# A change to a kernel

A Trainium2 kernel in Tile for eight cores. Each change is traced through the code before it is run; then its result is given, and at the end why.

## The inputs

From the reference program:

~~~python
D_MODEL = 2048
BATCH = 1
SEQ = 256
DEPTH = 1
CHUNK = 64
M_WIDTH = D_MODEL // 2
R_WIDTH = D_MODEL - M_WIDTH
M_HEADS = 4
M_HEAD_DIM = M_WIDTH // M_HEADS
R_BLOCKS = 8
R_BLOCK_DIM = R_WIDTH // R_BLOCKS
CONV_WIDTH = 4
LRU_C = 8.0
N_GROUPS = 4
EXPERTS_PER_GROUP = 8
N_EXPERTS = N_GROUPS * EXPERTS_PER_GROUP
TOP_K = 2
D_EXPERT = D_MODEL // 4
MOE_BLOCK = 128
EPS = 1e-6
IN_SPLITS = [M_WIDTH, M_WIDTH, M_WIDTH, M_WIDTH, M_HEADS, M_HEADS, R_WIDTH, R_WIDTH]
IN_WIDTH = sum(IN_SPLITS)
kernel_name = 'hybrid_mlstm_rglru_hmoe_block'
_first_inputs = setup_float32
_narrow_inputs = setup_float32
~~~

The reference program's inputs, by name, type and shape, before any split over the cores:

~~~text
x: bfloat16 [1, 256, 2048]
c: bfloat16 [1, 2048]
w_ada: bfloat16 [1, 2048, 12288]
b_ada: bfloat16 [1, 12288]
w_in: bfloat16 [1, 2048, 6152]
b_gates: bfloat16 [1, 8]
conv_qk: bfloat16 [1, 4, 2048]
mh_norm_g: bfloat16 [1, 1024]
lru_conv_w: bfloat16 [1, 4, 1024]
lru_conv_b: bfloat16 [1, 1024]
w_lru_a: bfloat16 [1, 8, 128, 128]
b_lru_a: bfloat16 [1, 1024]
w_lru_x: bfloat16 [1, 8, 128, 128]
b_lru_x: bfloat16 [1, 1024]
lru_lambda: bfloat16 [1, 1024]
lru_norm_g: bfloat16 [1, 1024]
w_out: bfloat16 [1, 2048, 2048]
w_group: bfloat16 [1, 2048, 4]
b_group: bfloat16 [1, 4]
w_router: bfloat16 [1, 2048, 32]
b_router: bfloat16 [1, 32]
w_e_gate: bfloat16 [1, 32, 2048, 512]
w_e_up: bfloat16 [1, 32, 2048, 512]
w_e_down: bfloat16 [1, 32, 512, 2048]
final_g: bfloat16 [2048]
~~~

## The kernel

This version passes the check below. Parts that the changes do not touch are left out, as marked.

~~~python
import numpy as np
from contextlib import ExitStack
from concourse import bass, mybir
BF = mybir.dt.bfloat16
F32 = mybir.dt.float32
I32 = mybir.dt.int32
OP = mybir.AluOpType
AF = mybir.ActivationFunctionType
AX = mybir.AxisListType
A4 = ("core_a", "core_b")
A8 = ("core_a", "core_b", "hbm")
ALL = [list(range(8))]
EPS = 1e-6
LN64 = 4.1588830833596715
def input_shard_spec():
    return {
        "mh_norm_g": (None, A4),
        "lru_conv_w": (None, None, A4),
        "lru_conv_b": (None, A4),
        "b_lru_a": (None, A4),
        "b_lru_x": (None, A4),
        "lru_lambda": (None, A4),
# ... lines 23 to 30 left out
def kernel(tc, ins, outs):
    nc = tc.nc
    V, S, G, T, Y = nc.vector, nc.scalar, nc.gpsimd, nc.tensor, nc.sync
    tab = np.zeros((8, 16), np.float32)
    for r in range(8):
        tab[r, r] = 1.0
        tab[r, 8 + r // 2] = 1.0
    sel_tab = nc.inline_tensor(tab)
    pid = nc.partition_id()
    h4 = pid // 2
    par = pid % 2
    with tc.sbuf_pool(name="cst", bufs=1) as cst, tc.sbuf_pool(name="wring", bufs=11) as wring, \
            tc.sbuf_pool(name="big", bufs=3) as big, tc.sbuf_pool(name="sm", bufs=2) as sm, \
            tc.psum_pool(name="pa", bufs=4) as pa, tc.psum_pool(name="pb", bufs=4) as pb:
        def bank(pool=pb):
            return pool.tile([128, 512], F32, name="bank")
        def wtile():
            return wring.tile([128, 4096], BF, name="w")
        def bigt(dt=BF):
            return big.tile([128, 4096], BF, name="bigt")
        ag1 = cst.tile([128, 8, 4], F32, name="ag1")
        agh = cst.tile([128, 8, 38], F32, name="agh")
        yall = cst.tile([128, 8, 2, 256], BF, name="yall")
        x1all = cst.tile([128, 8, 2, 256], BF, name="x1all")
        lgall = cst.tile([128, 8, 2, 37], F32, name="lgall")
        rs = yall
        fin = x1all
        fss = cst.tile([128, 8, 2], F32, name="fss")
        stream = []
        def dep(inst, other, sync=False):
            tc.add_manual_dep(inst.ins, other.ins.name, mybir.DependencyInfo(mybir.DependencyClass.Sync if sync else mybir.DependencyClass.NoSync, mybir.DependencyReason.DATA), reason="order")
        def bulk1(out, in_, **kw):
            d = Y.dma_start(out=out, in_=in_, **kw)
            if len(stream) >= 4:
                dep(d, stream[-4], True)
            stream.append(d)
        def bulk(out, in_, split, **kw):
            for q in range(4):
                if split == 1 and out.shape[1] == 2:
                    o, i = out[:, q // 2, (q % 2) * 1024:(q % 2 + 1) * 1024], in_[:, q // 2, (q % 2) * 1024:(q % 2 + 1) * 1024]
                else:
                    w = out.shape[1] // 4
                    o, i = out[:, q * w:(q + 1) * w], in_[:, q * w:(q + 1) * w]
                bulk1(o, i, **kw)
        def table(name, after):
            p = S.preload_act_table_set(name)
            if after is not None:
                dep(p, after)
            return p
        cT = cst.tile([128, 16], BF, name="cT")
        Y.dma_start(out=cT[:], in_=ins["c"][0].rearrange("(p a) -> p a", a=16))
        prow = cst.tile([14, 256], BF, name="prow")
        cq = ins["conv_qk"][0].rearrange("j (g c) -> j g c", g=2)
        Y.dma_start(out=prow[0:4, :], in_=cq[:, 0, bass.ds(h4 * 256, 256)])
        x_sb = big.tile([128, 2, 2048], BF, name="bigt")
        xv = ins["x"][0].rearrange("(t p) c -> p t c", p=128)
        Y.dma_start(out=x_sb[:, 0], in_=xv[:, 0])
        Y.dma_start(out=x_sb[:, 1], in_=xv[:, 1])
        idf = cst.tile([128, 128], F32, name="idf")
        G.memset(idf[:], 0.0)
        G.affine_select(out=idf[:], in_=idf[:], compare_op=OP.not_equal, fill=1.0, base=0, pattern=[[-1, 128]], channel_multiplier=1)
        brow = cst.tile([6, 256], BF, name="brow")
        G.dma_start(out=brow[:], in_=ins["b_ada"][0].rearrange("(s r c) -> s r c", s=6, r=8)[:, bass.ds(pid, 1), :].rearrange("s r c -> s (r c)"))
        G.dma_start(out=prow[4:8, :], in_=cq[:, 1, bass.ds(h4 * 256, 256)])
        for i, n in enumerate(["mh_norm_g", "lru_conv_b", "b_lru_a", "b_lru_x", "lru_lambda", "lru_norm_g"]):
            G.dma_start(out=prow[8 + i:9 + i, :], in_=ins[n][:])
        G.dma_start(out=prow[0:4, :], in_=ins["lru_conv_w"][0], cond=par > 0)
        wav = ins["w_ada"][0].rearrange("(p a) (s r c) -> p a s r c", p=128, s=6, r=8)
        wada = {}
        def load_ada(s):
            t = wtile()
            v = t[:].rearrange("p (a c) -> p a c", c=256)
            bulk(v, wav[:, :, s, bass.ds(pid, 1), :].rearrange("p a r c -> p a (r c)"), 8)
            wada[s] = v
        load_ada(1)
        load_ada(0)
        wr = cst.tile([128, 2, 36], BF, name="wr")
        bg = cst.tile([1, 8], BF, name="bg")
        brt = cst.tile([1, 36], BF, name="brt")
        fgb = cst.tile([128, 256], BF, name="fgb")
        wlr = cst.tile([128, 2, 2, 128], BF, name="wlr")
        oh = cst.tile([128, 16], F32, name="oh")
        xsh = cst.tile([128, 2, 256], BF, name="xsh")
        wiv = ins["w_in"][0].rearrange("(a p) c -> p a c", p=128)
        c0 = par * 4104
        def load_in(c, cond=None):
            t = wtile()
            v = t[:].rearrange("p (a c) -> p a c", c=256)
            kw = {} if cond is None else dict(cond=cond)
            bulk(v, wiv[:, :, bass.ds(c, 256)], 8, **kw)
            return v
# ... lines 122 to 124 left out
        wg = cst.tile([128, 16, 8], BF, name="wg")
        Y.dma_start(out=wg[:], in_=wiv[:, :, 4096:4104])
        G.dma_start(out=oh[:], in_=sel_tab[bass.ds(pid, 1), :].rearrange("o c -> (o c)").partition_broadcast(128))
        G.dma_start(out=bg[:], in_=ins["b_gates"][:])
        Y.dma_start(out=wlr[:, 0], in_=ins["w_lru_a"][0].rearrange("n c d -> c n d"), cond=par > 0)
        Y.dma_start(out=wlr[:, 1], in_=ins["w_lru_x"][0].rearrange("n c d -> c n d"), cond=par > 0)
        wC = load_in(h4 * 256 + 2048, evn)
        wD = load_in(h4 * 256 + 3072, evn)
        Y.dma_start(out=xsh[:], in_=xv[:, :, bass.ds(pid * 256, 256)])
        G.dma_start(out=wr[:, :, 0:4], in_=ins["w_group"][0].rearrange("(i p) c -> p i c", p=128))
        G.dma_start(out=wr[:, :, 4:36], in_=ins["w_router"][0].rearrange("(i p) c -> p i c", p=128))
        G.dma_start(out=brt[:, 0:4], in_=ins["b_group"][:])
        G.dma_start(out=brt[:, 4:36], in_=ins["b_router"][:])
# ... lines 138 to 144 left out
        Y.dma_start(out=fgb[:], in_=ins["final_g"][:].partition_broadcast(128))
        wex = []
        ev = [ins[n][0].rearrange("(g r) a b -> g r a b", r=8) for n in ("w_e_gate", "w_e_up", "w_e_down")]
        for j in range(4):
            tl = []
            for k in range(3):
                src = ev[k][j, bass.ds(pid, 1)].rearrange("r a b -> (r a) b").rearrange("(a p) f -> p a f", p=128)
                n = 8 if k < 2 else 2
                for q in range(2):
                    t = wtile()
                    v = t[:].rearrange("p (a f) -> p a f", a=n)
                    bulk(v, src[:, q * n:(q + 1) * n, :], n // 2)
                    tl.append(v)
            wex.append(tl)
        idb = cst.tile([128, 128], BF, name="idb")
        V.tensor_copy(idb[:], idf[:])
        onef = cst.tile([128, 128], F32, name="onef")
        V.memset(onef[:], 1.0)
        oneb = cst.tile([128, 256], BF, name="oneb")
        V.memset(oneb[:], 1.0)
        e6 = cst.tile([6, 6, 2], BF, name="e6")
        V.memset(e6[:], 0.0)
        V.tensor_copy(e6[:, :, 0], idf[0:6, 0:6])
        upf = cst.tile([128, 128], F32, name="upf")
        G.affine_select(out=upf[:], in_=onef[:], compare_op=OP.is_ge, fill=0.0, base=0, pattern=[[1, 128]], channel_multiplier=-1)
        sub = cst.tile([128, 128], BF, name="sub")
        G.affine_select(out=sub[:], in_=oneb[:, 0:128], compare_op=OP.is_gt, fill=0.0, base=0, pattern=[[1, 128]], channel_multiplier=-1)
        neg = cst.tile([128, 128], F32, name="neg")
        V.tensor_scalar(neg[:], upf[:], -1e30, 1e30, OP.mult, OP.add)
        iot = cst.tile([128, 256], BF, name="iot")
        G.iota(iot[:], pattern=[[1, 256]], base=1, channel_multiplier=0, allow_small_or_imprecise_dtypes=True)
        epst = cst.tile([128, 3], F32, name="epst")
# ... lines 177 to 180 left out
        def rsq(out, ssum, scale, tb=None):
            i = S.activation(out, ssum, AF.Ln, bias=eps, scale=scale)
            if tb is not None:
                dep(i, tb)
            return S.activation(out, out, AF.Exp, scale=-0.5)
        with tc.collective(replica_groups=ALL, sems=11, shared_outs=[ag1[:], agh[:], yall[:], x1all[:], lgall[:], fss[:]]) as cc:
            ct = sm.tile([128, 16], F32, name="ct")
# ... lines 188 to 191 left out
            cs = sm.tile([128, 16], F32, name="cs")
            V.tensor_tensor(cs[:], ct[:], cT[:], OP.mult)
            chl = cst.tile([128, 16, 2], BF, name="chl")
            V.tensor_copy(chl[:, :, 0], cs[:])
            V.tensor_tensor(chl[:, :, 1], cs[:], chl[:, :, 0], OP.subtract)
            mod = cst.tile([128, 6, 2], F32, name="mod")
# ... lines 198 to 210 left out
            ss = cst.tile([128, 3], F32, name="ss")
            rst = cst.tile([128, 2], F32, name="rst")
            sq = big.tile([128, 2, 2048], BF, name="bigt")
# ... lines 214 to 242 left out
            my1 = cst.tile([128, 4], F32, name="my1")
# ... lines 244 to 248 left out
            pc = cst.tile([128, 2, 14], F32, name="pc")
# ... lines 250 to 260 left out
            dg = mx.tile([128, 2, 2, 4, 128], BF, name="dg")
# ... lines 262 to 265 left out
            rawA = mx.tile([128, 2, 259], BF, name="rawA")
            rawB = mx.tile([128, 2, 259], BF, name="rawB")
# ... lines 268 to 278 left out
            ls = cst.tile([128, 2], F32, name="ls")
            lab = sm.tile([128, 2], F32, name="lab")
# ... lines 281 to 299 left out
            def conv(k, raw, p, after=None):
                for i in range(2):
                    for j in range(4):
                        m = T.matmul(p[:, i * 256:(i + 1) * 256], dg[:, k, i, j, :], raw[:, i, j:j + 256], start=(j == 0), stop=(j == 3))
                        if after is not None:
                            dep(m, after)
                            after = None
                return m
# ... lines 308 to 315 left out
            ysend = cst.tile([128, 2, 256], BF, name="ysend")
            gm = mx.tile([128, 2, 2, 4], F32, name="gm")
            V.tensor_tensor(gm[:].rearrange("p t k c -> p (t k) c"), gp[:, 0:16].rearrange("p (t c) -> p t c", c=4),
                            oh[:, 8:12].unsqueeze(1).broadcast_to([128, 4, 4]), OP.mult)
            gif = mx.tile([128, 2, 2], F32, name="gif")
            V.tensor_reduce(gif[:].rearrange("p t k -> p (t k)"), gm[:].rearrange("p t k c -> p (t k) c"), AX.X, OP.add)
            ig, fg = gif[:, :, 0], gif[:, :, 1]
            lf = mx.tile([128, 2], F32, name="lf")
            ab = mx.tile([128, 2], F32, name="ab")
# ... lines 325 to 330 left out
            lfb = mx.tile([128, 2, 128], F32, name="lfb")
# ... lines 332 to 334 left out
            def cums(after):
                dep(T.matmul(fp[:, 0:1], upf[:], lf[:, 0:1], start=True, stop=True), after)
                T.matmul(fp[:, 1:2], onef[:], lf[:, 0:1], start=True, stop=False)
                T.matmul(fp[:, 1:2], upf[:], lf[:, 1:2], start=False, stop=True)
                T.matmul(fp[:, 256:384], lfb[:, 0], upf[:], start=True, stop=True)
                T.matmul(fp[:, 384:512], lfb[:, 0], onef[:], start=True, stop=False)
                return T.matmul(fp[:, 384:512], lfb[:, 1], upf[:], start=False, stop=True)
            m = inproj(wB, rawB, m, cums)
            xr = mx.tile([128, 2, 256], F32, name="xr")
            xrb = mx.tile([128, 2, 256], BF, name="xrb")
# ... lines 345 to 347 left out
            ac = mx.tile([128, 2], F32, name="ac")
            V.tensor_tensor(ac[:], ig, fp[:, 0:2], OP.subtract)
            acb = mx.tile([128, 2], F32, name="acb")
            V.tensor_scalar(acb[:], ac[:], -LN64, None, OP.add)
            dgA = mx.tile([128, 2, 128], F32, name="dgA")
            for t in range(2):
                V.tensor_scalar(dgA[:, t], idf[:], ac[:, t:t + 1], None, OP.mult)
            wrf = cst.tile([128, 2, 36], F32, name="wrf")
            G.tensor_copy(wrf[:], wr[:])
            b8 = cst.tile([1, 36], F32, name="b8")
            G.tensor_scalar(b8[:], brt[:], 0.125, None, OP.mult)
            with tc.If(evn) as cnd:
# ... lines 360 to 362 left out
                zer = mx.tile([128, 256], F32, name="zer")
                V.memset(zer[:], 0.0)
                M = mx.tile([128, 256], F32, name="M")
                V.tensor_tensor_scan(M[:], ap[:, 0:256], zer[:], 0.0, OP.max, OP.max)
                X = mx.tile([128, 3, 128], F32, name="X")
# ... lines 368 to 370 left out
                E = mx.tile([128, 3, 128], F32, name="E")
                dep(S.activation(E[:, 0:2], X[:, 0:2], AF.Exp, bias=acb[:, 0:1], scale=-1.0), tb)
                S.activation(E[:, 2], X[:, 2], AF.Exp, bias=acb[:, 1:2], scale=-1.0)
                emb = mx.tile([128, 256], F32, name="emb")
# ... lines 375 to 379 left out
                for k, p in enumerate((cvA, cvB)):
                    th = mx.tile([128, 512], F32, name=f"th{k}")
                    lastk = S.activation(th[:], p[:], AF.Tanh, scale=0.5)
                    dep(lastk, tb)
                    qt = mx.tile([128, 2, 256], BF, name=f"qk{k}")
# ... lines 385 to 387 left out
                va = mx.tile([128, 2, 256], BF, name="va")
# ... lines 389 to 402 left out
                P = mx.tile([128, 3, 128], BF, name="P")
                V.tensor_tensor(P[:].rearrange("p a c -> p (a c)"), sp[:, 0:384], E[:].rearrange("p a c -> p (a c)"), OP.mult)
                og = mx.tile([128, 2, 256], F32, name="og")
                gh = mx.tile([128, 2], F32, name="gh")
                V.tensor_scalar(gh[:], pc[:, :, 8], 0.5, None, OP.mult)
                def oproj(i, lo, hi, p, after):
                    for a in range(lo, hi):
                        m = T.matmul(p[:, 0:256], wD[:, a, i * 128:(i + 1) * 128], hnT[:, a], start=(a == 0), stop=(a == 15))
                        if after is not None:
                            dep(m, after)
                            after = None
                    return m
# ... lines 415 to 420 left out
                den = mx.tile([128, 256], F32, name="den")
                d2 = mx.tile([128, 256], BF, name="d2")
# ... lines 423 to 428 left out
                nsq = mx.tile([128, 2, 256], BF, name="nsq")
# ... lines 430 to 443 left out
                ng = mx.tile([128, 2, 256], F32, name="nog")
# ... lines 445 to 457 left out
            with cnd.Else():
                hb = mx.tile([128, 2, 2], F32, name="hb")
# ... lines 460 to 462 left out
                for k in range(2):
                    p = bank()
                    tt = mx.tile([128, 2, 256], F32, name=f"tg{k}")
# ... lines 466 to 472 left out
                aa = mx.tile([128, 2, 256], F32, name="og")
# ... lines 474 to 476 left out
                ge = mx.tile([128, 2, 256], F32, name="th0")
                gq = mx.tile([128, 2, 256], F32, name="th1")
                V.scalar_tensor_tensor(gq[:], gr, 0.044715, gr, OP.mult, OP.mult)
                V.scalar_tensor_tensor(gq[:], gq[:], 1.0, gr, OP.add, OP.mult)
                tl_ = mx.tile([128, 2, 256], F32, name="tl")
# ... lines 482 to 498 left out
                ysq = mx.tile([128, 2, 256], BF, name="nsq")
                sp = bank()
                rr = mx.tile([128, 2, 256], F32, name="nog")
# ... lines 502 to 512 left out
            lt = lts.enter_context(tc.sbuf_pool(name="lt", bufs=2, reuse_waits="tile"))
            inc = cc.remote_dma_broadcast_einops(yall[:], ysend[:], remote_sem=cc.sems[1], repeat="R p i c -> S p R i c")
            lastT = adaln([3])
            payh = cst.tile([128, 38], F32, name="payh")
            shb = lt.tile([128, 2, 128], F32, name="shb2", bufs=1)
# ... lines 518 to 527 left out
            sc2 = cst.tile([128, 2], F32, name="sc2")
            V.tensor_scalar(sc2[:], mod[:, 4, :], 1.0, None, OP.add)
            wsc = cst.tile([128, 2, 36], F32, name="wsc")
# ... lines 531 to 533 left out
            xshT = cst.tile([128, 2, 256], F32, name="xshT")
# ... lines 535 to 547 left out
            x1T = cst.tile([128, 2, 256], F32, name="x1T")
            x1b = cst.tile([128, 2, 256], BF, name="x1b")
            sqT = lt.tile([128, 2, 256], F32, name="sqT", bufs=1)
            xsT = lt.tile([128, 2, 256], BF, name="xsT", bufs=1)
            pay = cst.tile([128, 2, 37], F32, name="pay")
# ... lines 553 to 589 left out
            def nxt():
                rot[0] += 1
                return P8[5 + rot[0] % 3]
            cc.wait_inc(cc.sems[2], inch, acquire=[agh[:]])
            lb = lt.tile([128, 36], F32, name="lb", bufs=1)
            V.tensor_reduce(lb[:], agh[:, :, 2:38].rearrange("p r c -> p c r"), AX.X, OP.add)
            cc.wait_inc(cc.sems[4], incl, acquire=[lgall[:]])
            lg = lt.tile([128, 2, 37], F32, name="lg", bufs=1)
            V.tensor_reduce(lg[:].rearrange("p t c -> p (t c)"), lgall[:].rearrange("p r t c -> p (t c) r"), AX.X, OP.add)
            r2 = cst.tile([128, 2], F32, name="r2")
            rsq(r2[:], lg[:, :, 36], 1.0 / 2048, tbr)
            L = lt.tile([128, 2, 36], F32, name="L", bufs=1)
            for t in range(2):
                V.scalar_tensor_tensor(L[:, t], lg[:, t, 0:36], r2[:, t:t + 1], lb[:], OP.mult, OP.add)
            gx = lt.tile([128, 2], F32, name="gx", bufs=1)
            V.tensor_reduce(gx[:], L[:, :, 0:4], AX.X, OP.max)
            ge = lt.tile([128, 2, 4], F32, name="gexp", bufs=1)
            V.tensor_tensor(ge[:], L[:, :, 0:4], gx[:].unsqueeze(2).broadcast_to([128, 2, 4]), OP.subtract)
            pen = lt.tile([128, 2, 4], F32, name="pen", bufs=1)
            V.tensor_scalar(pen[:], ge[:], 0.0, -1e30, OP.is_lt, OP.mult)
            S.activation(ge[:], ge[:], AF.Exp)
            Lm = lt.tile([128, 2, 4, 8], F32, name="Lm", bufs=1)
            for t in range(2):
                V.tensor_tensor(Lm[:, t], L[:, t, 4:36].rearrange("p (g e) -> p g e", g=4), pen[:, t].unsqueeze(2).broadcast_to([128, 4, 8]), OP.add)
            m8 = lt.tile([128, 2, 8], F32, name="m8", bufs=1)
            for t in range(2):
                V.max(m8[:, t], Lm[:, t].rearrange("p g e -> p (g e)"))
            sel = lt.tile([128, 2, 32], F32, name="sel", bufs=1)
            ms = lt.tile([128, 2, 4], F32, name="ms", bufs=1)
            msb = lt.tile([128, 2, 4], BF, name="msb", bufs=1)
            tmp = lt.tile([128, 8, 8], F32, name="tmp", bufs=1)
            tmp2 = lt.tile([128, 8, 8], F32, name="tmp2", bufs=1)
            ohv = oh[:, 0:8].unsqueeze(1).broadcast_to([128, 4, 8])
            for t in range(2):
                lv = Lm[:, t].rearrange("p g e -> p (g e)")
                V.tensor_scalar(sel[:, t], lv, m8[:, t, 1:2], None, OP.is_ge)
                V.tensor_tensor(tmp2[:, 4 * t:4 * t + 4], sel[:, t].rearrange("p (g e) -> p g e", g=4), ohv, OP.mult)
            V.tensor_reduce(ms[:].rearrange("p t g -> p (t g)"), tmp2[:], AX.X, OP.add)
            V.tensor_copy(msb[:], ms[:])
            pp = nxt()
            T.matmul(pp[:, 0:4], sub[:], msb[:, 0], start=True, stop=True)
            T.matmul(pp[:, 4:8], oneb[:, 0:128], msb[:, 0], start=True, stop=False)
            T.matmul(pp[:, 4:8], sub[:], msb[:, 1], start=False, stop=True)
            T.matmul(pp[:, 8:12], oneb[:, 0:128], msb[:, 0], start=True, stop=False)
            T.matmul(pp[:, 8:12], oneb[:, 0:128], msb[:, 1], start=False, stop=True)
            ci = cst.tile([1, 4], I32, name="ci")
            V.tensor_scalar(ci[:], pp[0:1, 8:12], 64.0, None, OP.max)
            ps_ = lt.tile([128, 2, 4], F32, name="ps_", bufs=1)
            V.scalar_tensor_tensor(ps_[:].rearrange("p t g -> p (t g)"), pp[:, 0:8], 1.0, ms[:].rearrange("p t g -> p (t g)"), OP.add, OP.mult)
            Sel = lt.tile([128, 4, 2, 256], BF, name="Sel", bufs=1)
            Wsl = lt.tile([128, 4, 2, 256], BF, name="Wsl", bufs=1)
            def select(j, after=None):
                for t in range(2):
                    i = V.tensor_scalar(Sel[:, j, t], iot[:], ps_[:, t, j:j + 1], r2[:, t:t + 1], OP.is_equal, OP.mult)
                    if after is not None:
                        dep(i, after)
            select(0)
            nm = lt.tile([128, 2], F32, name="nm", bufs=1)
            V.tensor_scalar(nm[:], m8[:, :, 0], -1.0, None, OP.mult)
            Pe = lt.tile([128, 2, 32], F32, name="Pe", bufs=1)
            es = lt.tile([128, 2], F32, name="es", bufs=1)
            gs = lt.tile([128, 2], F32, name="gs", bufs=1)
# ... lines 652 to 658 left out
            ws = lt.tile([128, 2, 4], F32, name="ws", bufs=1)
            for t in range(2):
                V.tensor_tensor(tmp[:, 4 * t:4 * t + 4], Pe[:, t].rearrange("p (g e) -> p g e", g=4), ohv, OP.mult)
            V.tensor_reduce(ws[:].rearrange("p t g -> p (t g)"), tmp[:], AX.X, OP.add)
            V.tensor_tensor(ws[:], ws[:], es[:].unsqueeze(2).broadcast_to([128, 2, 4]), OP.mult)
            cc.wait_inc(cc.sems[3], inc, acquire=[x1all[:]])
            acc = lt.tile([128, 2, 2048], BF, name="acc", bufs=1)
            y0s = lt.tile([128, 4, 2048], BF, name="y0s", bufs=1)
            pcs = lt.tile([128, 4, 2, 128], BF, name="pcs", bufs=1)
            regs, calls = [], []
            def dmm(j, o, l, rr_, **kw):
                if j < 0:
                    T.matmul(o, l, rr_, **kw)
                    return
                rg, mv = regs[j]
                m = T.matmul(o.shape_from_register(rg), l, rr_.shape_from_register(rg), **kw)
                tc.add_manual_dep(m.ins, mv.ins.name, mybir.DependencyInfo(mybir.DependencyClass.NoSync, mybir.DependencyReason.DATA), reason="shape")
            def gather(j):
                xg_t = bigt()
                xg = xg_t[:].rearrange("p (a c) -> p a c", c=256)
                for g in range(8):
                    p = P8[g % 3]
                    for k in range(2):
                        for t in range(2):
                            dmm(j or -1, p[:, k * 256:(k + 1) * 256], x1all[:, g, t, k * 128:(k + 1) * 128], Sel[:, j, t, :], start=(t == 0), stop=(t == 1))
                    if g in (2, 5) and j == 0:
                        ci2 = lt.tile([1, 4], I32, name="ci2")
                        dep(V.tensor_copy(ci2[:], ci[:]), last)
                        for q in range(2):
                            q += 2 * (g == 5)
                            cv = T.value_load(ci2[0:1, q:q + 1], min_val=64, max_val=256)
                            rg = T.shape_register(3 + q)
                            mv = T.move_shape([rg], [[(1, cv)]])
                            regs.append((rg, mv))
                    if g % 2 == 0:
                        last = V.tensor_tensor(xg[:, 2 * g:2 * g + 2], p[:].rearrange("p (k c) -> p k c", k=2), agh[:, g, 0:2].unsqueeze(2).broadcast_to([128, 2, 256]), OP.add)
                    else:
                        for k in range(2):
                            S.activation(xg[:, 2 * g + k], p[:, k * 256:(k + 1) * 256], AF.Identity, bias=agh[:, g, k:k + 1])
                return xg, last
            def slotT(j, st, out):
                pt = nxt()
                for t in range(2):
                    T.transpose(pt[:].bitcast(BF)[:, t * 128:(t + 1) * 128], Wsl[:, j, t, st * 128:(st + 1) * 128], idb[:])
                V.tensor_copy(out.rearrange("p t c -> p (t c)"), pt[:].bitcast(BF)[:, 0:256])
            def combine(js, t, ps, acc_first, stop):
                for c in range(4):
                    p = ps[c]
                    if acc_first:
                        T.matmul(p[:], idb[:], acc[:, t, c * 512:(c + 1) * 512], start=True, stop=False)
                    for q in js:
                        T.matmul(p[:], pcs[:, q, t, :], y0s[:, q, c * 512:(c + 1) * 512], start=(not acc_first and q == js[0]), stop=(stop and q == js[-1]))
            def evict(o, p, c):
                if c % 2:
                    V.tensor_copy(o, p[:])
                else:
                    S.copy(o, p[:])
            def down(j, hh, st, y):
                if j == 3 and st == 0:
                    ps4 = P8[5:8] + P8[0:1]
                    for ht in range(4):
                        for c in range(4):
                            T.matmul(ps4[c][:], hh[:, ht, st * 128:(st + 1) * 128], wex[j][4 + ht // 2][:, ht % 2, c * 512:(c + 1) * 512], start=(ht == 0), stop=(ht == 3))
                    for c in range(4):
                        evict(y[:, c * 512:(c + 1) * 512], ps4[c], c)
                else:
                    for c in range(4):
                        p = nxt()
                        for ht in range(4):
                            T.matmul(p[:], hh[:, ht, st * 128:(st + 1) * 128], wex[j][4 + ht // 2][:, ht % 2, c * 512:(c + 1) * 512], start=(ht == 0), stop=(ht == 3))
                        evict(y[:, c * 512:(c + 1) * 512], p, c)
            G.memset(acc[:], 0.0)
            xg, last0 = gather(0)
            for j in range(1, 4):
                select(j, last0)
            for j in range(4):
                for t in range(2):
                    dep(V.tensor_scalar(Wsl[:, j, t], iot[:], ps_[:, t, j:j + 1], ws[:, t, j:j + 1], OP.is_equal, OP.mult), last0)
            calls = [nc.values_load(ci[0:1, j:j + 1], min_val=64, max_val=256) for j in range(4)]
            for j in range(4):
                slotT(j, 0, pcs[:, j])
                hh = lt.tile([128, 4, 256], BF, name="hh")
                for ht in range(4):
                    p = P8[3 + ht % 2]
                    for k in range(2):
                        for a in range(16):
                            dmm(j, p[:, k * 256:(k + 1) * 256], wex[j][2 * k + a // 8][:, a % 8, ht * 128:(ht + 1) * 128], xg[:, a, :], start=(a == 0), stop=(a == 15))
                    si = lt.tile([128, 256], F32, name="si")
                    lsilu = S.activation(si[:], p[:, 0:256], AF.Silu)
                    dep(lsilu, tbs)
                    V.tensor_tensor(hh[:, ht], si[:], p[:, 256:512], OP.mult)
                if j < 3:
                    xg, _ = gather(j + 1)
                with tc.If(calls[j] > 128):
                    y1 = lt.tile([128, 2048], BF, name="y1", bufs=1)
                    down(j, hh, 1, y1)
                    p1 = lt.tile([128, 2, 128], BF, name="p1", bufs=1)
                    slotT(j, 1, p1[:])
                    for t in range(2):
                        for c in range(4):
                            p = nxt()
                            T.matmul(p[:], p1[:, t, :], y1[:, c * 512:(c + 1) * 512], start=True, stop=True)
                            V.tensor_tensor(acc[:, t, c * 512:(c + 1) * 512], acc[:, t, c * 512:(c + 1) * 512], p[:], OP.add)
                if j == 3:
                    combine([0, 1, 2], 0, P8[1:5], True, False)
                down(j, hh, 0, y0s[:, j])
                if j == 2:
                    for c in range(4):
                        p = nxt()
                        for q in range(3):
                            T.matmul(p[:], pcs[:, q, 1, :], y0s[:, q, c * 512:(c + 1) * 512], start=(q == 0), stop=(q == 2))
                        V.tensor_tensor(acc[:, 1, c * 512:(c + 1) * 512], acc[:, 1, c * 512:(c + 1) * 512], p[:], OP.add)
            snd_t = bigt()
            incr = []
            for t in range(2):
                ps4 = P8[1:5] if t == 0 else P8[5:8] + P8[0:1]
                for c in range(4):
                    p = ps4[c]
                    if t == 1:
                        T.matmul(p[:], idb[:], acc[:, t, c * 512:(c + 1) * 512], start=True, stop=False)
                    T.matmul(p[:], pcs[:, 3, t, :], y0s[:, 3, c * 512:(c + 1) * 512], start=False, stop=True)
                    evict(snd_t[:, t * 2048 + c * 512:t * 2048 + (c + 1) * 512], p, c)
                incr.append(cc.remote_dma_broadcast_einops(rs[:, :, t, :], snd_t[:, t * 2048:(t + 1) * 2048], remote_sem=cc.sems[5 + t], rearrange="R p (S c) -> S p R c"))
            tbf = table("natural_log_exp_and_others", lsilu)
            x1 = lt.tile([128, 2, 256], F32, name="x1", bufs=1)
            g2b = lt.tile([128, 256], F32, name="g2b", bufs=1)
# ... lines 785 to 790 left out
            for i in range(2):
                dgt = lt.tile([128, 128], F32, name="shb")
# ... lines 793 to 795 left out
            zb = cst.tile([128, 2, 256], BF, name="zb")
            zs = cst.tile([128, 2], F32, name="zs")
            ob = big.tile([128, 2, 2048], BF, name="bigt")
            ov = outs[0][0].rearrange("(t p) c -> p t c", p=128)
            incs = []
            for t in range(2):
# ... lines 802 to 805 left out
                z = lt.tile([128, 256], F32, name="z")
                V.tensor_tensor(z[:], p[:, 0:256], g2b[:], OP.mult)
                V.tensor_tensor(z[:], z[:], x1[:, t], OP.add)
                dmp = lt.tile([128, 256], F32, name="dmp")
# ... lines 810 to 814 left out
            for t in range(2):
                inc, inc2 = incs[t]
                cc.wait_inc(cc.sems[9 + t], inc2, acquire=[fss[:, :, t:t + 1]])
                fs = lt.tile([128, 1], F32, name="fs")
                V.tensor_reduce(fs[:], fss[:, :, t], AX.X, OP.add)
                fr = lt.tile([128, 1], F32, name="fr")
# ... lines 821 to 828 left out
~~~

## The check

Each version is built for the chip and then run in the instruction-level simulator with its race detector on. The run must end, and the outputs must be finite and agree with the reference within bounds. A version can fail by a data race, a semaphore race, a deadlock, NaN or inf, wrong values, a read of memory that it has not written, or a refusal by the build. The simulator fills memory that was never written with NaN and refuses most reads of bytes that still belong to an earlier tile. Tile gives a tile its slot at its first write; tiles of one tag take their slots in the order in which the code first writes them, while other ready work may be reordered; a deadlock over slots is found when the kernel is built. The race detector takes semaphore waits and drains, with what follows from them, as order. Queue order serves between TensorE's matmuls and transposes, except in the row-tile case below; on another engine it does not order a compute instruction's write after an earlier compute instruction's read, whatever the distance. It also counts as data races, when nothing orders them, two engines on one PSUM bank and 32-partition quadrant, reads included; two matmuls from different row tiles of one tiling mode into one bank and quadrant; and two Pool instructions in which different Q7 cores both read or both write the same 16 partitions, the cores being counted from each operand's start partition. A wait on an engine's compute instruction covers its earlier compute instructions. Most reads of SBUF or PSUM bytes last written under another tensor's name are refused, padding included.

## Change 1, to the kernel above

~~~diff
--- before.py
+++ after.py
@@ -31,10 +31,12 @@
 def kernel(tc, ins, outs):
     nc = tc.nc
     V, S, G, T, Y = nc.vector, nc.scalar, nc.gpsimd, nc.tensor, nc.sync
-    tab = np.zeros((8, 16), np.float32)
+    tab = np.zeros((8, 66), np.float32)
     for r in range(8):
         tab[r, r] = 1.0
-        tab[r, 8 + r // 2] = 1.0
+        tab[r, 32 + r // 2] = 1.0
+        tab[r, 36:42] = [4 * u + r // 2 + 1 for u in range(6)]
+        tab[r, 42:66] = range(8, 32)
     sel_tab = nc.inline_tensor(tab)
     pid = nc.partition_id()
     h4 = pid // 2
@@ -109,7 +111,7 @@
         brt = cst.tile([1, 36], BF, name="brt")
         fgb = cst.tile([128, 256], BF, name="fgb")
         wlr = cst.tile([128, 2, 2, 128], BF, name="wlr")
-        oh = cst.tile([128, 16], F32, name="oh")
+        oh = cst.tile([128, 66], F32, name="oh")
         xsh = cst.tile([128, 2, 256], BF, name="xsh")
         wiv = ins["w_in"][0].rearrange("(a p) c -> p a c", p=128)
         c0 = par * 4104
@@ -143,19 +145,15 @@
         bulk(wo, ins["w_out"][0].rearrange("(a p) c -> p a c", p=128), 8)
         load_ada(5)
         Y.dma_start(out=fgb[:], in_=ins["final_g"][:].partition_broadcast(128))
-        wex = []
-        ev = [ins[n][0].rearrange("(g r) a b -> g r a b", r=8) for n in ("w_e_gate", "w_e_up", "w_e_down")]
-        for j in range(4):
-            tl = []
-            for k in range(3):
-                src = ev[k][j, bass.ds(pid, 1)].rearrange("r a b -> (r a) b").rearrange("(a p) f -> p a f", p=128)
-                n = 8 if k < 2 else 2
-                for q in range(2):
-                    t = wtile()
-                    v = t[:].rearrange("p (a f) -> p a f", a=n)
-                    bulk(v, src[:, q * n:(q + 1) * n, :], n // 2)
-                    tl.append(v)
-            wex.append(tl)
+        wex0 = []
+        for k, n_ in enumerate(("w_e_gate", "w_e_up", "w_e_down")):
+            src = ins[n_][0, 0:8][bass.ds(pid, 1)].rearrange("r a b -> (r a) b").rearrange("(a p) f -> p a f", p=128)
+            n = 8 if k < 2 else 2
+            for q in range(2):
+                t = wtile()
+                v = t[:].rearrange("p (a f) -> p a f", a=n)
+                bulk(v, src[:, q * n:(q + 1) * n, :], n // 2)
+                wex0.append(v)
         idb = cst.tile([128, 128], BF, name="idb")
         V.tensor_copy(idb[:], idf[:])
         onef = cst.tile([128, 128], F32, name="onef")
@@ -316,7 +314,7 @@
             ysend = cst.tile([128, 2, 256], BF, name="ysend")
             gm = mx.tile([128, 2, 2, 4], F32, name="gm")
             V.tensor_tensor(gm[:].rearrange("p t k c -> p (t k) c"), gp[:, 0:16].rearrange("p (t c) -> p t c", c=4),
-                            oh[:, 8:12].unsqueeze(1).broadcast_to([128, 4, 4]), OP.mult)
+                            oh[:, 32:36].unsqueeze(1).broadcast_to([128, 4, 4]), OP.mult)
             gif = mx.tile([128, 2, 2], F32, name="gif")
             V.tensor_reduce(gif[:].rearrange("p t k -> p (t k)"), gm[:].rearrange("p t k c -> p (t k) c"), AX.X, OP.add)
             ig, fg = gif[:, :, 0], gif[:, :, 1]
@@ -614,36 +612,76 @@
             m8 = lt.tile([128, 2, 8], F32, name="m8", bufs=1)
             for t in range(2):
                 V.max(m8[:, t], Lm[:, t].rearrange("p g e -> p (g e)"))
+            NU = 6
             sel = lt.tile([128, 2, 32], F32, name="sel", bufs=1)
-            ms = lt.tile([128, 2, 4], F32, name="ms", bufs=1)
-            msb = lt.tile([128, 2, 4], BF, name="msb", bufs=1)
-            tmp = lt.tile([128, 8, 8], F32, name="tmp", bufs=1)
-            tmp2 = lt.tile([128, 8, 8], F32, name="tmp2", bufs=1)
-            ohv = oh[:, 0:8].unsqueeze(1).broadcast_to([128, 4, 8])
-            for t in range(2):
-                lv = Lm[:, t].rearrange("p g e -> p (g e)")
-                V.tensor_scalar(sel[:, t], lv, m8[:, t, 1:2], None, OP.is_ge)
-                V.tensor_tensor(tmp2[:, 4 * t:4 * t + 4], sel[:, t].rearrange("p (g e) -> p g e", g=4), ohv, OP.mult)
-            V.tensor_reduce(ms[:].rearrange("p t g -> p (t g)"), tmp2[:], AX.X, OP.add)
-            V.tensor_copy(msb[:], ms[:])
+            selb = lt.tile([128, 2, 32], BF, name="selb", bufs=1)
+            for t in range(2):
+                V.tensor_scalar(sel[:, t], Lm[:, t].rearrange("p g e -> p (g e)"), m8[:, t, 1:2], None, OP.is_ge)
+            V.tensor_copy(selb[:], sel[:])
             pp = nxt()
-            T.matmul(pp[:, 0:4], sub[:], msb[:, 0], start=True, stop=True)
-            T.matmul(pp[:, 4:8], oneb[:, 0:128], msb[:, 0], start=True, stop=False)
-            T.matmul(pp[:, 4:8], sub[:], msb[:, 1], start=False, stop=True)
-            T.matmul(pp[:, 8:12], oneb[:, 0:128], msb[:, 0], start=True, stop=False)
-            T.matmul(pp[:, 8:12], oneb[:, 0:128], msb[:, 1], start=False, stop=True)
-            ci = cst.tile([1, 4], I32, name="ci")
-            V.tensor_scalar(ci[:], pp[0:1, 8:12], 64.0, None, OP.max)
-            ps_ = lt.tile([128, 2, 4], F32, name="ps_", bufs=1)
-            V.scalar_tensor_tensor(ps_[:].rearrange("p t g -> p (t g)"), pp[:, 0:8], 1.0, ms[:].rearrange("p t g -> p (t g)"), OP.add, OP.mult)
-            Sel = lt.tile([128, 4, 2, 256], BF, name="Sel", bufs=1)
-            Wsl = lt.tile([128, 4, 2, 256], BF, name="Wsl", bufs=1)
+            T.matmul(pp[:, 0:32], sub[:], selb[:, 0], start=True, stop=True)
+            T.matmul(pp[:, 32:64], oneb[:, 0:128], selb[:, 0], start=True, stop=False)
+            T.matmul(pp[:, 32:64], sub[:], selb[:, 1], start=False, stop=True)
+            T.matmul(pp[:, 64:96], oneb[:, 0:128], selb[:, 0], start=True, stop=False)
+            T.matmul(pp[:, 64:96], oneb[:, 0:128], selb[:, 1], start=False, stop=True)
+            psel = lt.tile([128, 2, 32], F32, name="psel", bufs=1)
+            V.scalar_tensor_tensor(psel[:].rearrange("p t e -> p (t e)"), pp[:, 0:64], 1.0, sel[:].rearrange("p t e -> p (t e)"), OP.add, OP.mult)
+            ps_ = lt.tile([128, 2, NU + 1], F32, name="ps_", bufs=1)
+            ws = lt.tile([128, 2, NU + 1], F32, name="ws", bufs=1)
+            t8 = lt.tile([128, 2, 8], F32, name="t8", bufs=1)
+            oh8 = oh[:, 0:8].unsqueeze(1).broadcast_to([128, 2, 8])
+            V.tensor_tensor(t8[:], psel[:, :, 0:8], oh8, OP.mult)
+            V.tensor_reduce(ps_[:, :, 0:1], t8[:], AX.X, OP.add)
+            Sel = lt.tile([128, NU + 1, 2, 256], BF, name="Sel", bufs=1)
+            Wsl = lt.tile([128, NU + 1, 2, 256], BF, name="Wsl", bufs=1)
             def select(j, after=None):
                 for t in range(2):
                     i = V.tensor_scalar(Sel[:, j, t], iot[:], ps_[:, t, j:j + 1], r2[:, t:t + 1], OP.is_equal, OP.mult)
                     if after is not None:
                         dep(i, after)
-            select(0)
+                return i
+            lsel = select(0)
+            act = lt.tile([128, 24], F32, name="act", bufs=1)
+            dep(V.tensor_scalar(act[:], pp[:, 72:96], 0.0, None, OP.is_gt), lsel)
+            cnt = lt.tile([128, 32], F32, name="cnt", bufs=1)
+            V.tensor_copy(cnt[:], pp[:, 64:96])
+            cum = lt.tile([128, 24], F32, name="cum", bufs=1)
+            V.tensor_tensor_scan(cum[:], onef[:, 0:24], act[:], 0.0, OP.mult, OP.add)
+            V.tensor_tensor(act[:], act[:], cum[:], OP.mult)
+            U = lt.tile([128, NU, 24], F32, name="U", bufs=1)
+            V.tensor_tensor(U[:], act[:].unsqueeze(1).broadcast_to([128, NU, 24]), oh[:, 36:36 + NU].unsqueeze(2).broadcast_to([128, NU, 24]), OP.is_equal)
+            ti = lt.tile([1, NU, 24], F32, name="ti", bufs=1)
+            fi = lt.tile([1, 16], F32, name="fi", bufs=1)
+            ci = cst.tile([1, 16], I32, name="ci")
+            V.tensor_tensor(ti[:], U[0:1], oh[0:1, 42:66].unsqueeze(1).broadcast_to([1, NU, 24]), OP.mult)
+            V.tensor_reduce(fi[:, 8:8 + NU], ti[:], AX.X, OP.add)
+            V.tensor_copy(ci[:, 8:8 + NU], fi[:, 8:8 + NU])
+            tj = lt.tile([1, NU, 24], F32, name="tj", bufs=1)
+            V.tensor_tensor(tj[:], U[0:1], cnt[0:1, 8:32].unsqueeze(1).broadcast_to([1, NU, 24]), OP.mult)
+            V.tensor_reduce(fi[:, 1:1 + NU], tj[:], AX.X, OP.add)
+            tk = lt.tile([1, 8], F32, name="tk", bufs=1)
+            V.tensor_tensor(tk[:], cnt[0:1, 0:8], oh[0:1, 0:8], OP.mult)
+            V.tensor_reduce(fi[:, 0:1], tk[:], AX.X, OP.add)
+            ci2 = cst.tile([1, 8], I32, name="ci2")
+            V.tensor_scalar(ci2[:, 0:1 + NU], fi[:, 0:1 + NU], 64.0, None, OP.max)
+            V.tensor_scalar(tk[:, 0:NU], fi[:, 8:8 + NU], 0.0, None, OP.is_gt)
+            V.tensor_reduce(fi[:, 15:16], tk[:, 0:NU], AX.X, OP.add)
+            V.tensor_copy(ci2[:, 7:8], fi[:, 15:16])
+            wexu = []
+            for u in range(NU):
+                eid = Y.value_load(ci[0:1, 8 + u:9 + u], min_val=0, max_val=31)
+                tl = []
+                for k, n_ in enumerate(("w_e_gate", "w_e_up", "w_e_down")):
+                    src = ins[n_][0][bass.ds(eid, 1)].rearrange("r a b -> (r a) b")
+                    t = wtile()
+                    if k < 2:
+                        v = t[:].rearrange("p (a f) -> p a f", f=256)
+                        bulk(v, src.rearrange("(a p) f -> p a f", p=128)[:, :, bass.ds(par * 256, 256)], 8, cond=eid > 0)
+                    else:
+                        v = t[:].rearrange("p (a f) -> p a f", f=2048)
+                        bulk(v, src.rearrange("(h a p) f -> p h a f", p=128, a=2)[:, bass.ds(par, 1)].rearrange("p h a f -> p (h a) f"), 1, cond=eid > 0)
+                    tl.append(v)
+                wexu.append(tl)
             nm = lt.tile([128, 2], F32, name="nm", bufs=1)
             V.tensor_scalar(nm[:], m8[:, :, 0], -1.0, None, OP.mult)
             Pe = lt.tile([128, 2, 32], F32, name="Pe", bufs=1)
@@ -656,23 +694,24 @@
             tbs = table("silu_and_others", lastexp)
             V.tensor_tensor(es[:], es[:], gs[:], OP.mult)
             V.reciprocal(es[:], es[:])
-            ws = lt.tile([128, 2, 4], F32, name="ws", bufs=1)
-            for t in range(2):
-                V.tensor_tensor(tmp[:, 4 * t:4 * t + 4], Pe[:, t].rearrange("p (g e) -> p g e", g=4), ohv, OP.mult)
-            V.tensor_reduce(ws[:].rearrange("p t g -> p (t g)"), tmp[:], AX.X, OP.add)
-            V.tensor_tensor(ws[:], ws[:], es[:].unsqueeze(2).broadcast_to([128, 2, 4]), OP.mult)
+            for t in range(2):
+                V.tensor_scalar(Pe[:, t], Pe[:, t], es[:, t:t + 1], None, OP.mult)
             cc.wait_inc(cc.sems[3], inc, acquire=[x1all[:]])
             acc = lt.tile([128, 2, 2048], BF, name="acc", bufs=1)
-            y0s = lt.tile([128, 4, 2048], BF, name="y0s", bufs=1)
-            pcs = lt.tile([128, 4, 2, 128], BF, name="pcs", bufs=1)
-            regs, calls = [], []
+            ylast = lt.tile([128, 2048], BF, name="ylast", bufs=1)
+            pcl = lt.tile([128, 2, 128], BF, name="pcl", bufs=1)
+            regs = {}
+            def shape_of(j):
+                cv = T.value_load(ci2[0:1, j:j + 1], min_val=64, max_val=256)
+                rg = T.shape_register(3 + j % 2)
+                regs[j] = (rg, T.move_shape([rg], [[(1, cv)]]))
             def dmm(j, o, l, rr_, **kw):
                 if j < 0:
-                    T.matmul(o, l, rr_, **kw)
-                    return
+                    return T.matmul(o, l, rr_, **kw)
                 rg, mv = regs[j]
                 m = T.matmul(o.shape_from_register(rg), l, rr_.shape_from_register(rg), **kw)
                 tc.add_manual_dep(m.ins, mv.ins.name, mybir.DependencyInfo(mybir.DependencyClass.NoSync, mybir.DependencyReason.DATA), reason="shape")
+                return m
             def gather(j):
                 xg_t = bigt()
                 xg = xg_t[:].rearrange("p (a c) -> p a c", c=256)
@@ -681,15 +720,8 @@
                     for k in range(2):
                         for t in range(2):
                             dmm(j or -1, p[:, k * 256:(k + 1) * 256], x1all[:, g, t, k * 128:(k + 1) * 128], Sel[:, j, t, :], start=(t == 0), stop=(t == 1))
-                    if g in (2, 5) and j == 0:
-                        ci2 = lt.tile([1, 4], I32, name="ci2")
-                        dep(V.tensor_copy(ci2[:], ci[:]), last)
-                        for q in range(2):
-                            q += 2 * (g == 5)
-                            cv = T.value_load(ci2[0:1, q:q + 1], min_val=64, max_val=256)
-                            rg = T.shape_register(3 + q)
-                            mv = T.move_shape([rg], [[(1, cv)]])
-                            regs.append((rg, mv))
+                    if g == 3 and j == 0:
+                        shape_of(0)
                     if g % 2 == 0:
                         last = V.tensor_tensor(xg[:, 2 * g:2 * g + 2], p[:].rearrange("p (k c) -> p k c", k=2), agh[:, g, 0:2].unsqueeze(2).broadcast_to([128, 2, 256]), OP.add)
                     else:
@@ -701,85 +733,83 @@
                 for t in range(2):
                     T.transpose(pt[:].bitcast(BF)[:, t * 128:(t + 1) * 128], Wsl[:, j, t, st * 128:(st + 1) * 128], idb[:])
                 V.tensor_copy(out.rearrange("p t c -> p (t c)"), pt[:].bitcast(BF)[:, 0:256])
-            def combine(js, t, ps, acc_first, stop):
-                for c in range(4):
-                    p = ps[c]
-                    if acc_first:
-                        T.matmul(p[:], idb[:], acc[:, t, c * 512:(c + 1) * 512], start=True, stop=False)
-                    for q in js:
-                        T.matmul(p[:], pcs[:, q, t, :], y0s[:, q, c * 512:(c + 1) * 512], start=(not acc_first and q == js[0]), stop=(stop and q == js[-1]))
             def evict(o, p, c):
                 if c % 2:
                     V.tensor_copy(o, p[:])
                 else:
                     S.copy(o, p[:])
-            def down(j, hh, st, y):
-                if j == 3 and st == 0:
-                    ps4 = P8[5:8] + P8[0:1]
-                    for ht in range(4):
-                        for c in range(4):
-                            T.matmul(ps4[c][:], hh[:, ht, st * 128:(st + 1) * 128], wex[j][4 + ht // 2][:, ht % 2, c * 512:(c + 1) * 512], start=(ht == 0), stop=(ht == 3))
-                    for c in range(4):
-                        evict(y[:, c * 512:(c + 1) * 512], ps4[c], c)
-                else:
+            def addacc(pc_, y):
+                for t in range(2):
                     for c in range(4):
                         p = nxt()
-                        for ht in range(4):
-                            T.matmul(p[:], hh[:, ht, st * 128:(st + 1) * 128], wex[j][4 + ht // 2][:, ht % 2, c * 512:(c + 1) * 512], start=(ht == 0), stop=(ht == 3))
-                        evict(y[:, c * 512:(c + 1) * 512], p, c)
-            G.memset(acc[:], 0.0)
-            xg, last0 = gather(0)
-            for j in range(1, 4):
-                select(j, last0)
-            for j in range(4):
-                for t in range(2):
-                    dep(V.tensor_scalar(Wsl[:, j, t], iot[:], ps_[:, t, j:j + 1], ws[:, t, j:j + 1], OP.is_equal, OP.mult), last0)
-            calls = [nc.values_load(ci[0:1, j:j + 1], min_val=64, max_val=256) for j in range(4)]
-            for j in range(4):
-                slotT(j, 0, pcs[:, j])
+                        T.matmul(p[:], pc_[:, t, :], y[:, c * 512:(c + 1) * 512], start=True, stop=True)
+                        V.tensor_tensor(acc[:, t, c * 512:(c + 1) * 512], acc[:, t, c * 512:(c + 1) * 512], p[:], OP.add)
+            def down(hh, nh, wd, st, y):
+                ps4 = P8[5:8] + P8[0:1]
+                for ht in range(nh):
+                    for c in range(4):
+                        T.matmul(ps4[c][:], hh[:, ht, st * 128:(st + 1) * 128], wd(ht)[:, c * 512:(c + 1) * 512], start=(ht == 0), stop=(ht == nh - 1))
+                for c in range(4):
+                    evict(y[:, c * 512:(c + 1) * 512], ps4[c], c)
+            def expert(j, wg_, nh, wd, call, prev):
+                xg, last = gather(j)
+                if prev:
+                    addacc(pcl, ylast)
                 hh = lt.tile([128, 4, 256], BF, name="hh")
-                for ht in range(4):
+                for ht in range(nh):
                     p = P8[3 + ht % 2]
                     for k in range(2):
                         for a in range(16):
-                            dmm(j, p[:, k * 256:(k + 1) * 256], wex[j][2 * k + a // 8][:, a % 8, ht * 128:(ht + 1) * 128], xg[:, a, :], start=(a == 0), stop=(a == 15))
+                            dmm(j, p[:, k * 256:(k + 1) * 256], wg_(k, a)[:, ht * 128:(ht + 1) * 128], xg[:, a, :], start=(a == 0), stop=(a == 15))
                     si = lt.tile([128, 256], F32, name="si")
-                    lsilu = S.activation(si[:], p[:, 0:256], AF.Silu)
-                    dep(lsilu, tbs)
+                    dep(S.activation(si[:], p[:, 0:256], AF.Silu), tbs)
                     V.tensor_tensor(hh[:, ht], si[:], p[:, 256:512], OP.mult)
-                if j < 3:
-                    xg, _ = gather(j + 1)
-                with tc.If(calls[j] > 128):
+                with tc.If(call > 128):
                     y1 = lt.tile([128, 2048], BF, name="y1", bufs=1)
-                    down(j, hh, 1, y1)
+                    down(hh, nh, wd, 1, y1)
                     p1 = lt.tile([128, 2, 128], BF, name="p1", bufs=1)
                     slotT(j, 1, p1[:])
-                    for t in range(2):
-                        for c in range(4):
-                            p = nxt()
-                            T.matmul(p[:], p1[:, t, :], y1[:, c * 512:(c + 1) * 512], start=True, stop=True)
-                            V.tensor_tensor(acc[:, t, c * 512:(c + 1) * 512], acc[:, t, c * 512:(c + 1) * 512], p[:], OP.add)
-                if j == 3:
-                    combine([0, 1, 2], 0, P8[1:5], True, False)
-                down(j, hh, 0, y0s[:, j])
-                if j == 2:
-                    for c in range(4):
-                        p = nxt()
-                        for q in range(3):
-                            T.matmul(p[:], pcs[:, q, 1, :], y0s[:, q, c * 512:(c + 1) * 512], start=(q == 0), stop=(q == 2))
-                        V.tensor_tensor(acc[:, 1, c * 512:(c + 1) * 512], acc[:, 1, c * 512:(c + 1) * 512], p[:], OP.add)
+                    addacc(p1, y1)
+                slotT(j, 0, pcl[:])
+                down(hh, nh, wd, 0, ylast)
+                return last
+            G.memset(acc[:], 0.0)
+            tm = lt.tile([128, NU, 24], F32, name="tm", bufs=2)
+            for t in range(2):
+                V.tensor_tensor(tm[:], U[:], psel[:, t, 8:32].unsqueeze(1).broadcast_to([128, NU, 24]), OP.mult)
+                V.tensor_reduce(ps_[:, t, 1:1 + NU], tm[:], AX.X, OP.add)
+            for t in range(2):
+                tw = lt.tile([128, NU, 24], F32, name="tm", bufs=2)
+                V.tensor_tensor(tw[:], U[:], Pe[:, t, 8:32].unsqueeze(1).broadcast_to([128, NU, 24]), OP.mult)
+                V.tensor_reduce(ws[:, t, 1:1 + NU], tw[:], AX.X, OP.add)
+            V.tensor_tensor(t8[:], Pe[:, :, 0:8], oh8, OP.mult)
+            V.tensor_reduce(ws[:, :, 0:1], t8[:], AX.X, OP.add)
+            def wsel(j):
+                for t in range(2):
+                    V.tensor_scalar(Wsl[:, j, t], iot[:], ps_[:, t, j:j + 1], ws[:, t, j:j + 1], OP.is_equal, OP.mult)
+            wsel(0)
+            for j in range(1, NU + 1):
+                select(j)
+                wsel(j)
+            calls = [nc.values_load(ci2[0:1, j:j + 1], min_val=64, max_val=256) for j in range(NU + 1)]
+            nact = nc.values_load(ci2[0:1, 7:8], min_val=0, max_val=NU)
+            expert(0, lambda k, a: wex0[2 * k + a // 8][:, a % 8], 4, lambda ht: wex0[4 + ht // 2][:, ht % 2], calls[0], False)
+            for u in range(NU):
+                wu = wexu[u]
+                with tc.If(nact > u):
+                    shape_of(u + 1)
+                    expert(u + 1, lambda k, a: wu[k][:, a], 2, lambda ht: wu[2][:, ht], calls[u + 1], True)
             snd_t = bigt()
             incr = []
             for t in range(2):
                 ps4 = P8[1:5] if t == 0 else P8[5:8] + P8[0:1]
                 for c in range(4):
                     p = ps4[c]
-                    if t == 1:
-                        T.matmul(p[:], idb[:], acc[:, t, c * 512:(c + 1) * 512], start=True, stop=False)
-                    T.matmul(p[:], pcs[:, 3, t, :], y0s[:, 3, c * 512:(c + 1) * 512], start=False, stop=True)
+                    T.matmul(p[:], idb[:], acc[:, t, c * 512:(c + 1) * 512], start=True, stop=False)
+                    T.matmul(p[:], pcl[:, t, :], ylast[:, c * 512:(c + 1) * 512], start=False, stop=True)
                     evict(snd_t[:, t * 2048 + c * 512:t * 2048 + (c + 1) * 512], p, c)
                 incr.append(cc.remote_dma_broadcast_einops(rs[:, :, t, :], snd_t[:, t * 2048:(t + 1) * 2048], remote_sem=cc.sems[5 + t], rearrange="R p (S c) -> S p R c"))
-            tbf = table("natural_log_exp_and_others", lsilu)
+            tbf = table("natural_log_exp_and_others", None)
             x1 = lt.tile([128, 2, 256], F32, name="x1", bufs=1)
             g2b = lt.tile([128, 256], F32, name="g2b", bufs=1)
             p = nxt()
~~~

### Trace

1. Hunks in order.
 - `tab`/`oh` grow from 16 to 66 columns: one-hot rank 0:8, head one-hot 32:36, unit ranks 36:42, expert ids 42:66.
 - `gm` reads `oh[:, 32:36]`.
 - `wex` (24 `w` tiles) becomes `wex0` (6 tiles).
 - Routing covers all 32 experts: `selb`, `psel`, `act`, `cnt`, `cum`, `U`, `ci`, `ci2`. `wexu` adds 18 `w` tiles loaded from `eid`.
 - `Pe` is scaled in place. `y0s`/`pcs` become `ylast`/`pcl`.
 - Two shape registers alternate. `combine` goes and `addacc` comes. The expert body runs once plainly and six times in `tc.If(nact > u)`.
 - The last sum adds `acc` in both halves, and the last table load loses its `lsilu` edge.

2. Table indices. For r=5, `tab[5, 32+2]=1` and `tab[5,36:42]` is 3, 7, 11, 15, 19, 23. Columns 42:66 have 24 values, 8..31. The DMA broadcasts all 66 columns, so each `oh` slice is written before use. Printed readers use 0:8, 32:36, 36:42 and 42:66; `oh[:, 8:12]` is no longer read in printed lines.

3. Routing matmuls. `pp[:, 0:32]`, `32:64` and `64:96` are three groups in one bank. Could a later `start=True` destroy an earlier sum? By the Trainium skill, `first_mm` clears bits but not data. Each group ends before the next starts, and TensorE writes land in issue order. All three sums survive.
 `psel` is (prefix+1)*sel, viewed as 64 columns against 64. For t=1, columns 32:64 hold the t=0 total plus the strict prefix. `iot` starts at 1, so zero never matches. Only one input of each Vector instruction is in PSUM.

4. Active list. `act` uses columns 72:96, that is, experts 8..31. The scan computes 1*state+act, a running count. With active experts 8, 10, 11, `act*cum` is 1, 0, 2, 3, 0.... Pair 0 (rank 1) finds expert 8 at u=0; pair 2 (rank 3) finds 11; pair 3 finds nothing and gets id 0. For u=5, ranks 21..24 finish the 24 experts. None is lost.

5. Unwritten scalars? `fi` writes 0:1, 1:7, 8:14 and 15:16. Reads are 0:7, 8:14 and 15:16. `ci` writes 8:14 and `Y.value_load` reads 8..13. `ci2` writes 0:7 and 7:8, and reads cover 0..7. `tk` is filled over 0:8 first and 0:6 again later. Counts lie in 64..256, ids in 0 or 8..31, and `nact` in 0..6: all within the stated ranges.

6. Expert weights. Gate/up views are [128,16,256] with column offset `par*256`; `bulk` cuts dimension 1 into four pieces of 4. Down is [128,2,2048], taking the split==1 branch: q=0 gives row 0 columns 0:1024, q=3 gives row 1 columns 1024:2048. Down rows are h*256+a*128+p with h=par, matching hidden columns par*256+ht*128. Two ranks of a pair each add a half, so the sum is the whole expert. `wu[k][:, a]` gives 256 columns, and ht=0,1 slices them fully.

7. Conditional loads. When `eid` is 0 the DMA is skipped and the tile stays unwritten. Is it read? Only inside `tc.If(nact > u)`. Ids are filled contiguously in u for a rank, since unit ranks 4u+p+1 grow; `nact > u` therefore implies `eid > 0`.

8. Ring slots. The ring has 11. With `wex0` holding 6, u=0 takes 3 and u=1 takes 2. The third tile of u=1 waits. Gate/up of `wex0` (4 tiles) are last read before the inner If of expert 0, giving 9 slots for u=0..2. Down's 2 are freed after it, giving two tiles of u=3; the third takes one freed by unit 0. Does any read of u need a tile whose slot waits on u itself? For u=3 the last slot comes from unit 0, and for u=5 from units 1 and 2, which come earlier. No cycle appears. Loads written earlier in the code than an If yet scheduled after it were already required when 24 `wex` tiles shared the 11 slots.

9. Other slots. `bigt` has 3 and each `expert` takes one, with its readers inside the same call. `hh` and `si` have two slots and are read in the same call. `tm` has two slots: `tm` holds one, the first `tw` the other, and the second `tw` takes the one that `tm`'s last reduce frees. `y1` and `p1` have one each, used in successive blocks.

10. Shape registers. `shape_of(0)` sets 3, j=1 sets 4, j=2 sets 3 again. Could j=2 overwrite 3 under unit 0's matmuls? `shape_of(2)` lies inside `tc.If(nact > 1)`, whose contents cannot mix with outside work; expert 0's matmuls are outside, and the block's `addacc(pcl, ylast)` depends, through unit 0, on expert 0's `down`, which needs the `hh` that those matmuls give. `regs[j]` is set before each `dmm`: for j=0 at g==3, while gather(0) itself passes -1 and is static. Whether `T.shape_register(3)` may be asked for repeatedly is not visible.

11. Stale columns. With count 64, a gather writes 64 of 256 columns, while the eviction reads all 512 from `P8[g % 3]`. gather(0) filled those banks entirely under the same tile names. `down` also fills `P8[0]` entirely, so stale values are earlier finite outputs. Gate/up reads only the dynamic columns of `xg`; banks 3 and 4 keep older data there as before, and their first fill lies in lines left out. `Wsl` is zero past the count, so those rows do not count. The gate slice of `hh` is written for ht=0,1 and `down` reads only these.

12. Accumulation. Expert 0 leaves `pcl`/`ylast`; unit 1 calls `addacc(pcl, ylast)` before `slotT` rewrites `pcl`, and so on. After the last active unit the final loop adds acc (start) and pcl*ylast (stop) in both halves. With `nact=0`, expert 0 is still added once. `acc` is bf16 and takes at most six pending additions plus overflow ones: more rounding than the old PSUM sums, but still at bf16 scale.

13. Weights. `Pe` is multiplied by `es[:, t:t+1]` after the reciprocal, then reduced through `U` or `oh8`. `ps_` comes from masked `psel`, so unselected tokens never match. The lines that make `Pe` are left out, but `sel` keeps its name and shape.

14. Table edge. `table("natural_log_exp_and_others", None)` may move before a Silu. The Trainium skill says the compiler back end puts a load before every activation that needs one, so early placement costs time. The removed edge orders no data.

15. PSUM engines and space. P8 banks are whole tiles, so V, S and T accesses to one bank depend on each other through Tile. `Sel` and `Wsl` grow by 6144 bytes together; `y0s` and `pcs` shrink by 13824; the small new tiles take a few KiB at most. Net use falls.

16. Scalars held. Seven `calls` and `nact` per engine plus six `eid` on Y, against four before. The register limit is not printed, so this remains a build risk.

17. No printed line fails. The riskiest new access is the read of conditionally loaded `wexu` tiles, closed by `with tc.If(nact > u)` together with the contiguous unit ranks. What remains is nested Ifs, repeated shape registers and register pressure, none shown to fail. The forecast is a pass.

Verdict before the run: it passes the check (chance of passing: 68 in 100).

### Result

The version passed the check.

## Why change 1 passed

A near version read memory that it had not written, or went out of bounds:

~~~text
concourse.bass_interp.WorkerFailure: Worker process crashed during simulation: 7 (exit code 1), 8 (exit code 1)
Worker 7 raised RuntimeError: Attempt to read data for sbuf tensor w_1287 (id: 155) accessed memory that's potentially conflicting with
- w_1196 (line 50, id: 144)
(The other workers' errors are in this exception's `raised`, and on stderr.)
~~~

From that version to this one:

~~~diff
--- before.py
+++ after.py
@@ -665,5 +665,7 @@
             ci2 = cst.tile([1, 8], I32, name="ci2")
             V.tensor_scalar(ci2[:, 0:1 + NU], fi[:, 0:1 + NU], 64.0, None, OP.max)
-            V.tensor_copy(ci2[:, 7:8], cum[0:1, 23:24])
+            V.tensor_scalar(tk[:, 0:NU], fi[:, 8:8 + NU], 0.0, None, OP.is_gt)
+            V.tensor_reduce(fi[:, 15:16], tk[:, 0:NU], AX.X, OP.add)
+            V.tensor_copy(ci2[:, 7:8], fi[:, 15:16])
             wexu = []
             for u in range(NU):
@@ -791,9 +793,9 @@
                 wsel(j)
             calls = [nc.values_load(ci2[0:1, j:j + 1], min_val=64, max_val=256) for j in range(NU + 1)]
-            nact = nc.values_load(ci2[0:1, 7:8], min_val=0, max_val=24)
+            nact = nc.values_load(ci2[0:1, 7:8], min_val=0, max_val=NU)
             expert(0, lambda k, a: wex0[2 * k + a // 8][:, a % 8], 4, lambda ht: wex0[4 + ht // 2][:, ht % 2], calls[0], False)
             for u in range(NU):
                 wu = wexu[u]
-                with tc.If(nact > 4 * u):
+                with tc.If(nact > u):
                     shape_of(u + 1)
                     expert(u + 1, lambda k, a: wu[k][:, a], 2, lambda ht: wu[2][:, ht], calls[u + 1], True)
~~~

The easiest place to break is a unit that runs although its weights were never loaded. The loads into `wexu` carry `cond=eid > 0`, so a core without an expert for unit u leaves that `w` tile unwritten. Pair p gets the expert of rank 4u+p+1, so pairs can differ in the last unit.

The near version took `nact` from `cum[0:1, 23:24]`, the total of active experts among 8 to 31, and entered on `nact > 4 * u`. With a total of 4u+3, pairs 0 to 2 have an expert and pair 3 has `eid` 0, yet all four pairs enter. Pair 3 then reads a `w` tile whose slot still holds earlier bytes, which fits `w_1287` conflicting with `w_1196`. Two workers, 7 and 8, failed; if workers count from 1 these are ranks 6 and 7, which `r // 2` puts in pair 3.

Here `V.tensor_scalar(tk[:, 0:NU], fi[:, 8:8 + NU], 0.0, None, OP.is_gt)` and the reduce count this core's own nonzero ids. Ranks rise by 4 with u, so those ids fill units 0, 1, ... without a gap, and `tc.If(nact > u)` is true exactly where `eid > 0`. The rule, that most reads of bytes that still belong to an earlier tile are refused, comes from the check's text and the message.

The trace in hindsight. Step 7 decided it: it tied the conditional load to `tc.If(nact > u)` through contiguous ids, the point on which the near version failed.

Two slips in naming. Step 10 asks whether j=2 overwrites register 3 "under unit 0's matmuls"; unit 0 is j=1 and uses register 4, while register 3 belongs to expert 0, which the step's answer then names. Step 12 shifts the number in the same way: the "unit 1" that first calls `addacc(pcl, ylast)` is j=1, that is unit 0 (`u` = 0); its order of calls is right.

Steps 11, 13 and 15 leaned on left-out lines: first fills of banks 3 and 4, the making of `Pe`, the `P8` tiles. Step 14 guessed at table placement.

The pass settles for build and simulator the repeated shape registers, nested Ifs, scalar count, ring order and bf16 rounding. A chip was not run.

To carry over. When a load is conditional and its reader sits in a separate If, derive both conditions per core, including the last partly filled round, and check that the reader's implies the load's.
